# Final RMS norm: gain applied as the transposes land, and the closing scale split between VectorE and ScalarE

A Trainium2 kernel in raw Bass, reviewed for correctness before it was run.

## The reference

~~~python
import math
import jax
import jax.numpy as jnp
from jax import lax
import numpy as np
D_MODEL = 1024
BATCH = 1
SEQ = 256
DEPTH = 1
HEAD_DIM = 64
N_MOBA_HEADS = 4
MOBA_BLOCK = 256
MOBA_TOPK = 3
MOBA_Q_CHUNK = 32
N_DIFF_HEADS = 4
DIFF_HEAD_DIM = 32
DIFF_Q_BLOCK = 128
N_POOL_GROUPS = 4
POOL_GROUP = 64
POOL_WINDOWS = (2, 4, 8, 16)
N_DSA_HEADS = 4
N_IDX_HEADS = 4
IDX_HEAD_DIM = 32
DSA_TOPK = 256
DSA_Q_CHUNK = 64
N_BRANCHES = 4
BRANCH_WIDTH = 256
D_FF = 4 * D_MODEL
N_ALIBI_HEADS = N_MOBA_HEADS + N_DIFF_HEADS + N_DSA_HEADS
NORM_EPS = 1e-6
NEG_INF = -1e30
MOBA_W = N_MOBA_HEADS * HEAD_DIM
DIFF_W = N_DIFF_HEADS * 2 * DIFF_HEAD_DIM
POOL_W = N_POOL_GROUPS * POOL_GROUP
DSA_W = N_DSA_HEADS * HEAD_DIM
IDX_Q_W = N_IDX_HEADS * IDX_HEAD_DIM
IN_SPLITS = (MOBA_W, MOBA_W, MOBA_W, DIFF_W, DIFF_W, DIFF_W, POOL_W,
             DSA_W, DSA_W, DSA_W, IDX_Q_W, IDX_HEAD_DIM, N_IDX_HEADS)
IN_PROJ_WIDTH = 3 * MOBA_W + 3 * DIFF_W + POOL_W + 3 * DSA_W + IDX_Q_W + IDX_HEAD_DIM + N_IDX_HEADS
kernel_name = 'hybrid_gated_moba_diff_pool_dsa'
def rms_norm(x, g):
    xf = x.astype(jnp.float32)
    y = xf * lax.rsqrt(jnp.mean(xf * xf, axis=-1, keepdims=True) + NORM_EPS)
    return (y * g.astype(jnp.float32)).astype(x.dtype)
def alibi_slopes():
    n = N_ALIBI_HEADS
    return jnp.asarray(2.0 ** (-8.0 * np.arange(1, n + 1) / n), dtype=jnp.float32)
def _chunks(fn, seq, size):
    starts = jnp.arange(seq // size, dtype=jnp.int32) * size
    out = jnp.moveaxis(lax.map(fn, starts), 0, 1)
    return out.reshape((out.shape[0], seq) + out.shape[3:])
def moba_attention(q, k, v, slopes):
    B, S, H, Dh = q.shape
    f32 = jnp.float32
    q, k, v = q.astype(f32), k.astype(f32), v.astype(f32)
    n_blk = -(-S // MOBA_BLOCK)
    pad = ((0, 0), (0, n_blk * MOBA_BLOCK - S), (0, 0), (0, 0))
    kp, vp = jnp.pad(k, pad), jnp.pad(v, pad)
    kb = kp.reshape(B, n_blk, MOBA_BLOCK, H, Dh).transpose(0, 3, 1, 2, 4)
    vb = vp.reshape(B, n_blk, MOBA_BLOCK, H, Dh).transpose(0, 3, 1, 2, 4)
    k_mean = kb.mean(axis=3)
    n_sel = min(MOBA_TOPK, n_blk)
    scale = Dh ** -0.5
    blk_ids = jnp.arange(n_blk)
    offs = jnp.arange(MOBA_BLOCK)
    b_ix = jnp.arange(B)[:, None, None, None]
    h_ix = jnp.arange(H)[None, None, :, None]
    m = slopes[None, None, :, None]
    def chunk(start):
        qc = lax.dynamic_slice_in_dim(q, start, MOBA_Q_CHUNK, axis=1)
        t = start + jnp.arange(MOBA_Q_CHUNK)
        cur = start // MOBA_BLOCK
        gate = jnp.einsum('bqhd,bhnd->bqhn', qc, k_mean)
        gate = jnp.where(blk_ids < cur, gate, NEG_INF)
        _, sel = lax.top_k(gate, n_sel)
        kg = kb[b_ix, h_ix, sel]
        vg = vb[b_ix, h_ix, sel]
        s_sel = jnp.einsum('bqhd,bqhnkd->bqhnk', qc, kg) * scale
        pos_sel = sel[..., None] * MOBA_BLOCK + offs
        dist_sel = (t[None, :, None, None, None] - pos_sel).astype(f32)
        s_sel = jnp.where((sel < cur)[..., None], s_sel - m[..., None] * dist_sel, NEG_INF)
        k_own = lax.dynamic_slice_in_dim(kp, cur * MOBA_BLOCK, MOBA_BLOCK, axis=1)
        v_own = lax.dynamic_slice_in_dim(vp, cur * MOBA_BLOCK, MOBA_BLOCK, axis=1)
        s_own = jnp.einsum('bqhd,bkhd->bqhk', qc, k_own) * scale
        dist_own = (t[:, None] - (cur * MOBA_BLOCK + offs)[None, :]).astype(f32)[None, :, None, :]
        s_own = jnp.where(dist_own >= 0, s_own - m * dist_own, NEG_INF)
        s_all = jnp.concatenate([s_sel.reshape(B, MOBA_Q_CHUNK, H, n_sel * MOBA_BLOCK), s_own], axis=-1)
        p = jax.nn.softmax(s_all, axis=-1)
        p_sel = p[..., :n_sel * MOBA_BLOCK].reshape(B, MOBA_Q_CHUNK, H, n_sel, MOBA_BLOCK)
        p_own = p[..., n_sel * MOBA_BLOCK:]
        return (jnp.einsum('bqhnk,bqhnkd->bqhd', p_sel, vg)
                + jnp.einsum('bqhk,bkhd->bqhd', p_own, v_own))
    return _chunks(chunk, S, MOBA_Q_CHUNK)
def diff_attention(q, k, v, slopes, lam, lambda_init, subln_g):
    B, S, H, _, dh = q.shape
    f32 = jnp.float32
    q, k, v = q.astype(f32), k.astype(f32), v.astype(f32)
    scale = dh ** -0.5
    s_pos = jnp.arange(S)
    m = slopes[:, None, None, None]
    def block(start):
        qb = lax.dynamic_slice_in_dim(q, start, DIFF_Q_BLOCK, axis=1)
        t = start + jnp.arange(DIFF_Q_BLOCK)
        dist = (t[:, None] - s_pos[None, :]).astype(f32)
        s = jnp.einsum('bqhmd,bshmd->bhmqs', qb, k) * scale
        s = jnp.where(dist >= 0, s - m * dist, NEG_INF)
        p = jax.nn.softmax(s, axis=-1)
        a = p[:, :, 0] - lam * p[:, :, 1]
        return jnp.einsum('bhqs,bshe->bqhe', a, v)
    o = _chunks(block, S, DIFF_Q_BLOCK)
    o = o * lax.rsqrt(jnp.mean(o * o, axis=-1, keepdims=True) + NORM_EPS) * subln_g
    return o * (1.0 - lambda_init)
def pool_mixer(u, w_pool, pool_scale):
    B, S, _ = u.shape
    uf = u.astype(jnp.float32)
    cs = jnp.cumsum(uf, axis=1)
    t = jnp.arange(S)
    outs = []
    for g, w in enumerate(POOL_WINDOWS):
        c_g = cs[..., g * POOL_GROUP:(g + 1) * POOL_GROUP]
        lower = jnp.pad(c_g[:, :S - w], ((0, 0), (w, 0), (0, 0)))
        cnt = jnp.minimum(t + 1, w).astype(jnp.float32)[None, :, None]
        outs.append((c_g - lower) / cnt - uf[..., g * POOL_GROUP:(g + 1) * POOL_GROUP])
    d = jnp.stack(outs, axis=2)
    y = jnp.einsum('bsgc,gce->bsge', d, w_pool).reshape(B, S, POOL_W)
    return (y * pool_scale).astype(u.dtype)
def dsa_attention(q, k, v, iq, ik, iw, slopes):
    B, S, H, Dh = q.shape
    f32 = jnp.float32
    q, k, v = q.astype(f32), k.astype(f32), v.astype(f32)
    iq, ik = iq.astype(f32), ik.astype(f32)
    iw = iw.astype(f32) * N_IDX_HEADS ** -0.5
    n_sel = min(DSA_TOPK, S // 4)
    s_pos = jnp.arange(S)
    b_ix = jnp.arange(B)[:, None, None]
    m = slopes[None, None, :, None]
    def chunk(start):
        qc = lax.dynamic_slice_in_dim(q, start, DSA_Q_CHUNK, axis=1)
        iqc = lax.dynamic_slice_in_dim(iq, start, DSA_Q_CHUNK, axis=1)
        iwc = lax.dynamic_slice_in_dim(iw, start, DSA_Q_CHUNK, axis=1)
        t = start + jnp.arange(DSA_Q_CHUNK)
        rel = jax.nn.relu(jnp.einsum('bqhd,bsd->bqhs', iqc, ik) * IDX_HEAD_DIM ** -0.5)
        score = jnp.einsum('bqhs,bqh->bqs', rel, iwc)
        score = jnp.where(s_pos[None, None, :] <= t[None, :, None], score, NEG_INF)
        _, sel = lax.top_k(score, n_sel)
        kg = k[b_ix, sel]
        vg = v[b_ix, sel]
        dist = (t[None, :, None] - sel).astype(f32)[:, :, None, :]
        s = jnp.einsum('bqhd,bqnhd->bqhn', qc, kg) * Dh ** -0.5
        s = jnp.where(dist >= 0, s - m * dist, NEG_INF)
        p = jax.nn.softmax(s, axis=-1)
        return jnp.einsum('bqhn,bqnhd->bqhd', p, vg)
    return _chunks(chunk, S, DSA_Q_CHUNK)
def hybrid_layer(x, c_act, layer, slopes, w_ada, b_ada, norm1_g, w_in, diff_lambda, diff_subln_g,
                 w_pool, pool_scale, w_gate, b_gate, w_branch, w_out, norm2_g, w_ff1, w_ff2):
    B, S, D = x.shape
    f32 = jnp.float32
    mod = (c_act @ w_ada + b_ada)[:, None, :]
    sh1, sc1, g1, sh2, sc2, g2 = jnp.split(mod, 6, axis=-1)
    h = rms_norm(x, norm1_g) * (1.0 + sc1) + sh1
    proj = h @ w_in
    offsets = np.cumsum(IN_SPLITS)[:-1].tolist()
    aq, ak, av, bq, bk, bv, pu, dq, dk, dv, iq, ik, iw = jnp.split(proj, offsets, axis=-1)
    slopes_a, slopes_b, slopes_d = slopes[0::3], slopes[1::3], slopes[2::3]
    y_a = moba_attention(aq.reshape(B, S, N_MOBA_HEADS, HEAD_DIM), ak.reshape(B, S, N_MOBA_HEADS, HEAD_DIM),
                         av.reshape(B, S, N_MOBA_HEADS, HEAD_DIM), slopes_a).reshape(B, S, MOBA_W)
    lambda_init = 0.8 - 0.6 * math.exp(-0.3 * layer)
    lq1, lk1, lq2, lk2 = diff_lambda.astype(f32)
    lam = jnp.exp(jnp.sum(lq1 * lk1)) - jnp.exp(jnp.sum(lq2 * lk2)) + lambda_init
    qk_shape = (B, S, N_DIFF_HEADS, 2, DIFF_HEAD_DIM)
    y_b = diff_attention(bq.reshape(qk_shape), bk.reshape(qk_shape),
                         bv.reshape(B, S, N_DIFF_HEADS, 2 * DIFF_HEAD_DIM), slopes_b, lam, lambda_init,
                         diff_subln_g.astype(f32)).reshape(B, S, DIFF_W)
    y_c = pool_mixer(pu, w_pool, pool_scale)
    y_d = dsa_attention(dq.reshape(B, S, N_DSA_HEADS, HEAD_DIM), dk.reshape(B, S, N_DSA_HEADS, HEAD_DIM),
                        dv.reshape(B, S, N_DSA_HEADS, HEAD_DIM), iq.reshape(B, S, N_IDX_HEADS, IDX_HEAD_DIM),
                        ik, iw, slopes_d).reshape(B, S, DSA_W)
    terms = []
    for i, y in enumerate((y_a, y_b, y_c, y_d)):
        gate = jax.nn.sigmoid((h @ w_gate[i] + b_gate[i]).astype(f32))
        terms.append(gate * (y.astype(x.dtype) @ w_branch[i]))
    merged = (terms[0] + terms[1] + terms[2] + terms[3]).astype(x.dtype)
    x = x + g1 * (merged @ w_out)
    h2 = rms_norm(x, norm2_g) * (1.0 + sc2) + sh2
    ff = jnp.square(jax.nn.relu(h2 @ w_ff1)) @ w_ff2
    return x + g2 * ff
def setup_inputs(seed: int = 0) -> dict:
    key = jax.random.key(seed)
    ks = jax.random.split(key, 20)
    D = D_MODEL
    def nrm(k, shape, scale):
        return jax.random.normal(k, shape, jnp.float32) * scale
    return {
        'x': nrm(ks[0], (BATCH, SEQ, D), 1.0),
        'c': nrm(ks[1], (BATCH, D), 1.0),
        'w_ada': nrm(ks[2], (DEPTH, D, 6 * D), 0.5 * D ** -0.5),
        'b_ada': nrm(ks[3], (DEPTH, 6 * D), 0.02),
        'norm1_g': 1.0 + nrm(ks[4], (DEPTH, D), 0.02),
        'w_in': nrm(ks[5], (DEPTH, D, IN_PROJ_WIDTH), D ** -0.5),
        'diff_lambda': nrm(ks[6], (DEPTH, 4, DIFF_HEAD_DIM), 0.1),
        'diff_subln_g': 1.0 + nrm(ks[7], (DEPTH, 2 * DIFF_HEAD_DIM), 0.02),
        'w_pool': nrm(ks[8], (DEPTH, N_POOL_GROUPS, POOL_GROUP, POOL_GROUP), POOL_GROUP ** -0.5),
        'pool_scale': 1.0 + nrm(ks[9], (DEPTH, POOL_W), 0.1),
        'w_gate': nrm(ks[10], (DEPTH, N_BRANCHES, D, D), D ** -0.5),
        'b_gate': nrm(ks[11], (DEPTH, N_BRANCHES, D), 0.02),
        'w_branch': nrm(ks[12], (DEPTH, N_BRANCHES, BRANCH_WIDTH, D), BRANCH_WIDTH ** -0.5),
        'w_out': nrm(ks[13], (DEPTH, D, D), D ** -0.5),
        'norm2_g': 1.0 + nrm(ks[14], (DEPTH, D), 0.02),
        'w_ff1': nrm(ks[15], (DEPTH, D, D_FF), D ** -0.5),
        'w_ff2': nrm(ks[16], (DEPTH, D_FF, D), D_FF ** -0.5),
        'final_norm_g': 1.0 + nrm(ks[17], (D,), 0.02),
    }
def reference(x, c, w_ada, b_ada, norm1_g, w_in, diff_lambda, diff_subln_g, w_pool, pool_scale,
              w_gate, b_gate, w_branch, w_out, norm2_g, w_ff1, w_ff2, final_norm_g):
    slopes = alibi_slopes()
    c_act = jax.nn.silu(c)
    for l in range(DEPTH):
        x = hybrid_layer(x, c_act, l, slopes, w_ada[l], b_ada[l], norm1_g[l], w_in[l], diff_lambda[l],
                         diff_subln_g[l], w_pool[l], pool_scale[l], w_gate[l], b_gate[l], w_branch[l],
                         w_out[l], norm2_g[l], w_ff1[l], w_ff2[l])
    return rms_norm(x, final_norm_g)
_drawn_inputs = setup_inputs
def setup_inputs(seed=0):
    import zlib
    import numpy as np
    out = dict(_drawn_inputs(seed))
    spreads = {}
    factors = {'norm1_g': 4.557,
     'diff_lambda': 8.0,
     'diff_subln_g': 53.653,
     'pool_scale': 3.74,
     'b_gate': 8.0,
     'norm2_g': 19.935,
     'final_norm_g': 24.362}
    for name, (base, spread) in spreads.items():
        noise = np.random.default_rng([zlib.crc32(name.encode()), seed]).standard_normal(out[name].shape)
        drawn = base * np.exp(spread * noise) if base else spread * noise
        out[name] = jnp.asarray(drawn.astype(out[name].dtype))
    for name, factor in factors.items():
        out[name] = (out[name] * factor).astype(out[name].dtype)
    return out
~~~

## The kernel before

This version passed the check below.

Parts that the change does not touch are left out, as marked.

~~~python
import math
from contextlib import ExitStack
import numpy as np
import concourse.bass as bass
from concourse import mybir
P = 128
SEQ = 256
DM = 1024
KT = DM // P
TT = SEQ // P
SC = 256
SLAB = KT * SC
NP = DM // SC
DFF = 4 * DM
NH = 4
HD = 64
DHD = 32
IDXW = NH * DHD + DHD + NH
TOPK = SEQ // 4
EPS = 1e-6
NEG = -1e30
TAKEN = -3e38
LAMBDA_INIT = 0.8 - 0.6 * math.exp(-0.3 * 0)
WINDOWS = (2, 4, 8, 16)
PAD = 16
N_SLOPES = 3 * NH
RAW = 3
SPL = 4
LEAD = 3
# ... lines 30 to 33 left out
ALU = mybir.AluOpType
ACT = mybir.ActivationFunctionType
AX = mybir.AxisListType.X
COL = {}
# ... lines 38 to 42 left out
PROJ = ["idx", "dq", "dk", "aq", "ak", "av", "bq", "bk", "bv", "pu", "dv"]
MIXERS = ["a", "c", "b", "d"]
W = [("proj", n, 0) for n in PROJ]
# ... lines 46 to 48 left out
NW = len(W)
J = {w: j for j, w in enumerate(W)}
JP = {n: J[("proj", n, 0)] for n in PROJ}
GRING = 3
G = []
# ... lines 54 to 57 left out
EMPTY = {}
USES = [0] * GRING
# ... lines 60 to 68 left out
ADA = list(range(4, 24))
ADA0 = 4
ADA_GROUP = {j: ADA0 + i for i, j in enumerate((6, 9, 12, 14, 17, 18, 21, 22, 23, 26, 27, 28))}
ORDER = [("ada", 0), ("ada", 1), ("w", 0), ("ada", 2), ("ada", 3)] + [("w", j) for j in range(1, LEAD)]
# ... lines 73 to 77 left out
POS = {x: s for s, x in enumerate(ORDER)}
NORD = len(ORDER)
FADA = ADA0 + len(ADA_GROUP)
FF_SLABS = 2 * NP
FF_ALL = FF_SLABS + 1
assert FF_ALL % RAW == 0 and FF_SLABS % SPL == 0
VROW = {"c": 0, "b_ada": 8, "norm1": 56, "norm2": 64, "b_gate": 72, "pool": 104}
NVEC = 106
# ... lines 86 to 94 left out
def build(nc, x, c, w_ada, b_ada, norm1_g, w_in, diff_lambda, diff_subln_g, w_pool, pool_scale,
          w_gate, b_gate, w_branch, w_out, norm2_g, w_ff1, w_ff2, final_norm_g, out):
    with ExitStack() as ctx:
        def sb(name, shape, dt=F32):
            return ctx.enter_context(nc.sbuf_tensor(name, shape, dt))
        def over(name, at, shape):
            return nc.alloc_sbuf_tensor_at(name, shape, F32R, offset=at)
        def sem(name):
            return ctx.enter_context(nc.semaphore(name))
# ... lines 104 to 122 left out
        NB = NH * (P + SEQ)
# ... lines 124 to 127 left out
        g_lo = over("g_lo", big_at + 4 * KT * SEQ, [P, KT, SEQ])
        gf = big[:, 0:DM]
        scratch = sb("scratch", [P, 2 * NB])
        prob, probT = scratch[:, 0:NB], scratch[:, NB:2 * NB]
# ... lines 132 to 137 left out
        tg = sb("tg", [P, NP, 2 * SEQ])
        x_nat = tg[:, :, :].rearrange("p a b -> p (a b)").rearrange("p (t d) -> p t d", t=TT)
        prod = sb("prod", [P, 2, 2 * SEQ])
        merged = sb("merged", [P, KT * SEQ])
        xn = merged[:, :].rearrange("p (t s) -> p t s", s=SEQ)
        acc = sb("acc", [P, 2, 2, SC])
        win = sb("win", [P, 2, PAD + SEQ])
# ... lines 145 to 165 left out
        top8 = sb("top8", [P, 2, 8])
        iw = sb("iw", [P, TT, NH])
        smax = sb("smax", [P, 8])
        nmax = sb("nmax", [P, 8])
        rsum = sb("rsum", [P, 8])
        rinv = sb("rinv", [P, 8])
        rs = sb("rs", [P, 4, 8])
        bank = [ctx.enter_context(nc.psum_tensor(f"bank{b}", [P, 512], F32)) for b in range(3)]
        att = ctx.enter_context(nc.psum_tensor("att", [P, 3, 512], F32))
        adab = ctx.enter_context(nc.psum_tensor("adab", [P, 512], F32))
        misc = ctx.enter_context(nc.psum_tensor("misc", [P, 512], F32))
        attf = att[:, :, :].rearrange("p b n -> p (b n)")
        accb = [att[:, 0, :], att[:, 1, :], att[:, 2, :], misc[:, :]]
        natb = [bank[0][:, :], bank[1][:, :], bank[2][:, :], adab[:, :]]
        raw_landed = [sem(f"raw_landed{i}") for i in range(RAW)]
        x_landed = sem("x_landed")
# ... lines 182 to 188 left out
        small_landed = sem("small_landed")
        gf_landed = sem("gf_landed")
        out_landed = sem("out_landed")
        consts_ready = sem("consts_ready")
# ... lines 193 to 201 left out
        th_ready = sem("th_ready")
        lam_ready = sem("lam_ready")
        ada_acc = sem("ada_acc")
        ada_sum = sem("ada_sum")
        ada_read = sem("ada_read")
        ada_step = sem("ada_step")
        hin_hi = sem("hin_hi")
        hin = sem("hin")
        hi_done = sem("hi_done")
        slab_done = sem("slab_done")
        slab_used = sem("slab_used")
        branch_out = sem("branch_out")
        bank_read = [sem(f"bank_read{b}") for b in range(GRING)]
        att_ready = sem("att_ready")
        att_read = sem("att_read")
        misc_ready = sem("misc_ready")
        misc_read = sem("misc_read")
        rel_ready = sem("rel_ready")
        bias_ready = sem("bias_ready")
        sel_ready = sem("sel_ready")
        dbias_ready = sem("dbias_ready")
        shift_ready = sem("shift_ready")
        prob_ready = sem("prob_ready")
        probT_ready = sem("probT_ready")
        y_ready = sem("y_ready")
        d_ready = sem("d_ready")
        yhi_ready = sem("yhi_ready")
        yb_ready = sem("yb_ready")
        gate_ready = sem("gate_ready")
        prod_ready = sem("prod_ready")
        added = sem("added")
        mhi_ready = sem("mhi_ready")
        m_ready = sem("m_ready")
        x2_ready = sem("x2_ready")
        f_hi_ready = sem("f_hi_ready")
        f_ready = sem("f_ready")
        f_sq = sem("f_sq")
        x3_ready = sem("x3_ready")
        nat_ready = sem("nat_ready")
        nat_sq = sem("nat_sq")
        o_ready = sem("o_ready")
        act_step = sem("act_step")
        dve_step = sem("dve_step")
        pool_step = sem("pool_step")
        pe_step = sem("pe_step")
        def slab_source(what):
            if what[0] == "ada":
                q = ADA[what[1]]
                return w_ada[0, :, q * SC:(q + 1) * SC].rearrange("(k p) n -> p k n", p=P)
            kind, name, n = W[what[1]]
            if kind == "proj":
                width = IDXW if name == "idx" else SC
                return w_in[0, :, COL[name]:COL[name] + width].rearrange("(k p) n -> p k n", p=P)
            if kind == "gate":
                return w_gate[0, "abcd".index(name), :, n * SC:(n + 1) * SC].rearrange("(k p) n -> p k n", p=P)
            if kind == "branch":
                return w_branch[0, "abcd".index(name)].rearrange("(k p) n -> p k n", p=P)
            return w_out[0, :, n * SC:(n + 1) * SC].rearrange("(k p) n -> p k n", p=P)
        def raw_view(s, k, n):
            return raw[:, s % RAW, 0:k * n].rearrange("p (k n) -> p k n", k=k)
        def split_view(t, j, k=KT):
            return t[:, j % SPL, :].rearrange("p (k n) -> p k n", k=k)
        def landed(eng, s, chunks=0):
            eng.wait_ge(raw_landed[s % RAW], chunks * (16 * FF_ALL // RAW) + 16 * (s // RAW + 1))
        def bank_empty(eng, g):
            kind, n = EMPTY[g]
            eng.wait_ge({"bank": bank_read[g % GRING], "prod": prod_ready, "x2": x2_ready}[kind], n)
        def S0(h):
            return slice(h * P, (h + 1) * P)
        def S1(h):
            return slice(NH * P + h * SEQ, NH * P + (h + 1) * SEQ)
        MISC = ["vec", "shift", "iwT", "iw", "pv_a", "yt_a", "pv_b0", "pool", "pv_b1", "yt_b", "pv_d", "yt_d"]
        ATT = [("idx", 1), ("s_a", 1), ("t_a", 2), ("s_b0", 1), ("t_b0", 2), ("s_b1", 1),
               ("t_b1", 2), ("s_d", 1), ("t_d", 2)]
        attn = [n for n, _ in ATT]
        SOFT = ["a", "b0", "b1", "d"]
        YS = ["a", "c", "b", "d"]
        def misc_n(name):
            return MISC.index(name)
        def att_reads_before(name):
            return sum(r for _, r in ATT[:attn.index(name)])
        block = ctx.enter_context(nc.Block())
        @block.sync
        def _(sp):
            def rows(name, src):
                n = src.shape[0]
                sp.dma_start(vec[VROW[name]:VROW[name] + n, :], src).then_inc(vec_landed, 16)
            rows("c", c[0].rearrange("(r n) -> r n", n=P))
            rows("b_ada", b_ada[0].rearrange("(r n) -> r n", n=P))
            rows("norm1", norm1_g[0].rearrange("(r n) -> r n", n=P))
            rows("norm2", norm2_g[0].rearrange("(r n) -> r n", n=P))
            rows("b_gate", b_gate[0].rearrange("i (r n) -> (i r) n", n=P))
            rows("pool", pool_scale[0].rearrange("(r n) -> r n", n=P))
            sp.dma_start(x_nat, x[0].rearrange("(t p) d -> p t d", p=P)).then_inc(x_landed, 16)
            for s, what in enumerate(ORDER):
                if what[0] == "ada" and what[1] < NP:
                    i = what[1]
                    src = w_ada[0, :, i * SC:(i + 1) * SC].rearrange("(k p) n -> p k n", p=P)
                    sp.dma_start(shift_w[i], src).then_inc(shift_landed[i], 16)
                if s >= RAW:
                    sp.wait_ge(slab_done, s - RAW + 1)
                src = slab_source(what)
                sp.dma_start(raw_view(s, src.shape[1], src.shape[2]), src).then_inc(raw_landed[s % RAW], 16)
            with sp.Fori(0, DFF // DM) as ch:
                for k in range(FF_ALL):
                    s = NORD + k
                    sp.wait_ge(slab_done, ch * FF_ALL + (s - RAW + 1))
                    if k < NP:
                        src = w_ff1[0, :, bass.ts(ch * NP + k, SC)]
                    elif k == NP:
                        src = w_ada[0, :, bass.ts(ch + ADA[FADA], SC)]
                    else:
                        src = w_ff2[0, bass.ts(ch, DM), (k - NP - 1) * SC:(k - NP) * SC]
                    sp.dma_start(raw_view(s, KT, SC), src.rearrange("(k p) n -> p k n", p=P))\
                      .then_inc(raw_landed[s % RAW], 16)
            for t in range(TT):
                sp.wait_ge(o_ready, 2 * (t + 1))
                sp.dma_start(out[0, t * P:(t + 1) * P, :], merged[:, t * DM:(t + 1) * DM]).then_inc(out_landed, 16)
            sp.wait_ge(out_landed, 16 * TT)
        @block.gpsimd
        def _(pool):
            step = Count(pool_step)
            def settle(ins):
                step.inc(ins)
                pool.wait_ge(pool_step, step.n)
            settle(nc.gpsimd.memset(ident[:, :], 0.0))
            nc.gpsimd.affine_select(out=ident[:, :], in_=ident[:, :], compare_op=ALU.not_equal, fill=1.0, base=0,
                                    pattern=[[-1, P]], channel_multiplier=1).then_inc(consts_ready, 1)
            nc.gpsimd.memset(eps[:, :], EPS)
            nc.gpsimd.memset(zeros[:, :], 0.0)
            nc.gpsimd.memset(ones[:, :], 1.0).then_inc(consts_ready, 1)
            for t, lo, n in ((0, 0, P), (1, P, SEQ)):
                settle(nc.gpsimd.iota(causal[:, lo:lo + n], [[1, n]], base=-t * P, channel_multiplier=-1,
                                      allow_small_or_imprecise_dtypes=True))
                last = nc.gpsimd.affine_select(out=causal[:, lo:lo + n], in_=causal[:, lo:lo + n],
                                               compare_op=ALU.is_ge, fill=NEG, base=t * P, pattern=[[-1, n]],
                                               channel_multiplier=1)
            last.then_inc(consts_ready, 1)
            settle(nc.gpsimd.iota(icnt[:, :, :], [[0, 2], [1, SEQ]], base=1, channel_multiplier=0,
                                  allow_small_or_imprecise_dtypes=True))
            for g, wd in enumerate(WINDOWS):
                r = slice(HD * (g % 2), HD * (g % 2) + HD)
                settle(nc.gpsimd.tensor_scalar(icnt[r, g // 2, :], icnt[r, g // 2, :], float(wd), None, ALU.min))
            nc.gpsimd.memset(wpool[:, :, :], 0.0).then_inc(consts_ready, 1)
            nc.gpsimd.memset(win[:, :, 0:PAD], 0.0).then_inc(consts_ready, 1)
            pool.wait_ge(rstd_ready, 1)
            nc.gpsimd.tensor_tensor(xn, xT[:, :, :], rstd[:, :].unsqueeze(1).broadcast_to([P, KT, SEQ]),
                                    ALU.mult).then_inc(xn_ready, 1)
            pool.wait_ge(row_ready, 1)
            nc.gpsimd.memset(uT[:, :, 0:PAD], 0.0).then_inc(consts_ready, 1)
            pool.wait_ge(sel_ready, 1)
            pool.wait_ge(bias_ready, 3)
            for lo, n, at in ((0, P, 0), (P, SEQ, NH * P)):
                b = bias[2][:, at:at + NH * n].rearrange("p (h n) -> p h n", h=NH)
                last = nc.gpsimd.tensor_tensor(b, b, score[:, lo:lo + n].unsqueeze(1).broadcast_to([P, NH, n]), ALU.add)
            last.then_inc(dbias_ready, 1)
            for i in range(NP, NP * len(MIXERS)):
                n = i % NP
                pool.wait_ge(prod_ready, i + 1)
                m = merged[:, n * 2 * SEQ:(n + 1) * 2 * SEQ]
                if i >= 2 * NP:
                    pool.wait_ge(added, i - 2 * NP + 1)
# ... lines 364 to 368 left out
        def _(act):
# ... lines 370 to 397 left out
            act.wait_ge(ss_ready, 1)
            nc.scalar.activation(root[:, 0:2], attf[:, 0:2], ACT.Sqrt, bias=eps[:, 0:1], scale=1.0 / DM)\
                .then_inc(root_ready, 1)
            def hi(j):
# ... lines 402 to 480 left out
            for j in range(NW + 1):
# ... lines 482 to 527 left out
                if j == NW - NP:
                    nc.scalar.activation(root[:, 3:4], eps[:, 0:1], ACT.Sqrt)
                    for n in range(NP):
                        act.wait_ge(added, NP * (len(MIXERS) - 2) + n + 1)
                        nc.scalar.mul(g_hi[:, 2 * n:2 * n + 2, :],
                                      merged[:, n * 2 * SEQ:(n + 1) * 2 * SEQ].rearrange("p (t s) -> p t s", t=2),
                                      0.5).then_inc(mhi_ready, 1)
                if j > NW - NP:
                    n = j - 1 - (NW - NP)
                    act.wait_ge(x2_ready, n + 1)
                    nc.scalar.activation(sq[:, 2 * n:2 * n + 2, :], xT[:, 2 * n:2 * n + 2, :], ACT.Square)\
                        .then_inc(sq_ready, 1)
                if j == NW - NP and j + LEAD < NW:
                    hi(j + LEAD)
                elif j + LEAD >= NW and j + LEAD - NW < NP - 1:
                    hi_ff(j + LEAD - NW, 0)
            act.wait_ge(ss_ready, 2)
            nc.scalar.activation(root[:, 0:2], attf[:, 0:2], ACT.Sqrt, bias=eps[:, 0:1], scale=1.0 / DM)\
                .then_inc(root_ready, 1)
            for k in range(KT):
                act.wait_ge(xn_ready, 2 + k)
                nc.scalar.activation(h_hi[:, k, :], xn[:, k, :], ACT.Identity, bias=mod[:, 24 + k:25 + k],
                                     scale=aff[:, 1, k:k + 1]).then_inc(hin_hi, 1)
            hi_ff(NP - 1, 0)
            act.dma_start(gf, final_norm_g.partition_broadcast(P)).then_inc(gf_landed, 16)
            def chunk(ch, last_chunk):
                for k in range(NP):
                    b = k % 2
                    act.wait_ge(slab_used, ch * FF_SLABS + (NW + k + 1))
                    nc.scalar.activation(tg[:, k, :], bank[b][:, :], ACT.Relu).then_inc(bank_read[b], 1)
                    act.wait_ge(bank_read[b], ch * 2 + (USES[b] + k // 2 + 1))
                    nc.scalar.activation(f_hi[:, 2 * k:2 * k + 2, :],
                                         tg[:, k, :].rearrange("p (t s) -> p t s", t=2), ACT.Square).then_inc(f_hi_ready, 1)
                    hi_ff(NP + k, ch)
                if not last_chunk:
                    for k in range(NP):
                        hi_ff(k, ch + 1)
            with act.Fori(0, DFF // DM - 1) as ch:
                chunk(ch, False)
            chunk(DFF // DM - 1, True)
            for half in range(2):
                for t in range(TT):
                    act.wait_ge(nat_ready, 2 * half + t + 1)
                    nc.scalar.activation(scratch[:, (2 * half + t) * 512:(2 * half + t + 1) * 512], natb[2 * t + half], ACT.Square,
                                         accum_out=rsum[:, 2 * t + half:2 * t + half + 1]).then_inc(nat_sq, 1)
            act.wait_ge(rstd_ready, 3)
            nc.scalar.activation(rinv[:, 0:2], nmax[:, 0:2], ACT.Sqrt, bias=eps[:, 0:1], scale=1.0 / DM)\
                .then_inc(root_ready, 1)
        @block.vector
        def _(dve):
            step = Count(dve_step)
            def settle(ins):
                step.inc(ins)
                dve.wait_ge(dve_step, step.n)
            V = nc.vector
            dve.wait_ge(vec_ready, 1)
            V.tensor_copy(vT[:, :], misc[:, 0:NVEC]).then_inc(vt_ready, 1)
            dve.wait_ge(vt_ready, 1)
            V.tensor_scalar(hgate[:, :], vT[:, VROW["b_gate"]:VROW["b_gate"] + NH * KT], 0.5, None, ALU.mult)\
             .then_inc(misc_read, 1)
            dve.wait_ge(th_ready, 1)
            settle(V.scalar_tensor_tensor(cact[:, 1, :], cact[:, 0, :], 1.0, vT[:, 0:KT], ALU.add, ALU.mult))
            V.tensor_scalar(cact[:, 0, :], cact[:, 1, :], 0.5, None, ALU.mult).then_inc(cact_ready, 1)
            dve.wait_ge(cact_ready, 1)
            def spread(n):
                dve.wait_ge(root_ready, n)
                settle(V.reciprocal(root[:, 0:2], root[:, 0:2]))
                for t in range(TT):
                    last = V.tensor_scalar(yn[:, t * P:(t + 1) * P], ident[:, :], root[:, t:t + 1], None, ALU.mult)
                last.then_inc(diag_ready, 1)
                dve.wait_ge(wide_ready, n)
                V.tensor_copy(rstd[:, :], attf[:, 0:SEQ]).then_inc(rstd_ready, 1)
            def ada_chain(a, s, ch=0, par=None):
                par = a % 2 if par is None else par
                landed(dve, s, ch)
                if a >= 2:
                    dve.wait_ge(ada_sum, ch + (a - 1 if a < FADA else a))
                r = raw_view(s, KT, SC)
                for k in range(KT):
                    o = acc[:, par, k % 2, :]
                    if k < 2:
                        ins = V.tensor_scalar(o, r[:, k, :], cact[:, 0, k:k + 1], None, ALU.mult)
                    else:
                        dve.wait_ge(ada_step, ch * KT + (KT * a + k - 1))
                        ins = V.scalar_tensor_tensor(o, r[:, k, :], cact[:, 0, k:k + 1], o, ALU.mult, ALU.add)
                    ins.then_inc(ada_step, 1)
                dve.wait_ge(ada_step, ch * KT + KT * (a + 1))
                V.tensor_tensor(acc[:, par, 0, :], acc[:, par, 0, :], acc[:, par, 1, :], ALU.add)\
                 .then_inc(slab_done, 1)
# ... lines 617 to 675 left out
            V.reduce_sum(lams[:, 0:2], yn[:, 0:2 * DHD].rearrange("p (i n) -> p i n", i=2), AX).then_inc(lam_ready, 1)
            settle(V.tensor_scalar(subg[:, :], subg[:, :], 1.0 - LAMBDA_INIT, None, ALU.mult))
            def lo_ff(k, ch):
                j = NW + k
# ... lines 680 to 683 left out
            def shift(name, i, scale):
# ... lines 685 to 689 left out
                for h in range(NH):
                    V.tensor_tensor_reduce(out=prob[:, S0(h)], in0=attf[:, S0(h)], in1=bias[i][:, S0(h)], scale=1.0,
                                           scalar=-3e38, op0=ALU.add, op1=ALU.max, accum_out=smax[:, h:h + 1])
                    last = V.tensor_tensor_reduce(out=prob[:, S1(h)], in0=attf[:, S1(h)], in1=bias[i][:, S1(h)], scale=1.0,
                                                  scalar=-3e38, op0=ALU.add, op1=ALU.max,
                                                  accum_out=smax[:, NH + h:NH + h + 1])
                n = att_reads_before("s_" + name) + 1
                last.then_inc(att_read, 1)
                dve.wait_ge(att_read, n)
                V.tensor_scalar(nmax[:, :], smax[:, :], -scale, None, ALU.mult).then_inc(shift_ready, 1)
            def invert(name):
                dve.wait_ge(prob_ready, SOFT.index(name) + 1)
                settle(V.reciprocal(rinv[:, :], rsum[:, :]))
            def keep_probT(name):
                dve.wait_ge(att_ready, attn.index("t_" + name) + 1)
# ... lines 705 to 743 left out
            def gated(jb, n):
# ... lines 745 to 751 left out
                if i == 0:
                    dst = merged[:, n * 2 * SEQ:(n + 1) * 2 * SEQ]
                else:
                    dst = prod[:, n % 2, :]
# ... lines 756 to 761 left out
            for j in range(NW + 1):
# ... lines 763 to 778 left out
                if j == 2:
                    dve.wait_ge(misc_ready, misc_n("iw"))
                    V.tensor_scalar(iw[:, :, :], misc[:, 0:TT * NH].rearrange("p (t h) -> p t h", t=TT),
                                    NH ** -0.5, None, ALU.mult).then_inc(misc_read, 1)
                    dve.wait_ge(misc_read, misc_n("iw") + 1)
                    dve.wait_ge(att_read, 1)
# ... lines 785 to 796 left out
                if j == 7:
                    invert("a")
                    settle(V.reciprocal(icnt[:, :, :], icnt[:, :, :]))
                if j == 8:
                    keep_probT("a")
                if j == 9:
                    dve.wait_ge(misc_ready, misc_n("pv_a"))
                    V.tensor_tensor(heads(yn[:, :]), heads(misc[:, :]), wide(rinv[:, :]), ALU.mult).then_inc(misc_read, 1)
                    shift("b0", 1, DHD ** -0.5)
                if j == 10:
# ... lines 807 to 814 left out
                if j == 12:
                    dve.wait_ge(misc_ready, misc_n("pv_b0"))
                    V.tensor_tensor(heads(prod[:, 0, :]), heads(misc[:, :]), wide(rinv[:, :]), ALU.mult)\
                     .then_inc(misc_read, 1)
                    shift("b1", 1, DHD ** -0.5)
                    dve.wait_ge(th_ready, 2)
                    settle(V.tensor_tensor(lams[:, 4:5], lams[:, 2:3], lams[:, 3:4], ALU.subtract))
                    settle(V.tensor_scalar(lams[:, 5:6], lams[:, 4:5], LAMBDA_INIT, None, ALU.add))
                if j == 13:
                    y_lo_of("c", "pool")
                    invert("b1")
                    settle(V.tensor_scalar(rs[:, 0, :], rinv[:, :], lams[:, 5:6], None, ALU.mult))
                if j == 14:
                    keep_probT("b1")
# ... lines 829 to 837 left out
                if j == 20:
                    dve.wait_ge(misc_ready, misc_n("pv_d"))
                    V.tensor_tensor(heads(yn[:, :]), heads(misc[:, :]), wide(rinv[:, :]), ALU.mult).then_inc(misc_read, 1)
                if j == 23:
                    y_lo_of("d", "yt_d")
                if j == NW - NP:
                    for n in range(NP):
                        dve.wait_ge(mhi_ready, n + 1)
                        V.scalar_tensor_tensor(g_lo[:, 2 * n:2 * n + 2, :].rearrange("p t s -> p (t s)"),
                                               merged[:, n * 2 * SEQ:(n + 1) * 2 * SEQ], 0.5,
                                               g_hi[:, 2 * n:2 * n + 2, :].rearrange("p t s -> p (t s)").bitcast(F32),
                                               ALU.mult, ALU.subtract).then_inc(m_ready, 1)
# ... lines 850 to 864 left out
                if j == 16:
                    settle(V.tensor_scalar(rs[:, 2, :].bitcast(I32), rs[:, 1, :].bitcast(I32), -0.5, float(0x5F3759DF),
                                           ALU.mult, ALU.add))
                    settle(V.tensor_scalar(rs[:, 1, :], rs[:, 1, :], -0.5, None, ALU.mult))
                    for _ in range(4):
                        settle(V.tensor_tensor(rs[:, 3, :], rs[:, 2, :], rs[:, 2, :], ALU.mult))
                        settle(V.tensor_tensor(rs[:, 3, :], rs[:, 3, :], rs[:, 1, :], ALU.mult))
                        settle(V.scalar_tensor_tensor(rs[:, 2, :], rs[:, 3, :], 1.5, rs[:, 2, :], ALU.add, ALU.mult))
                if j == 17:
                    settle(V.tensor_tensor(heads(yn[:, :]), heads(yn[:, :]), wide(rs[:, 2, :]), ALU.mult))
                    V.tensor_tensor(heads(yn[:, :]), heads(yn[:, :]), subg[:, :].unsqueeze(1).broadcast_to([P, 8, HD]),
                                    ALU.mult).then_inc(y_ready, 1)
            spread(2)
            for k in range(KT):
                h_lo_of(k, 1)
            lo_ff(NP - 1, 0)
            ada_chain(FADA, NORD + NP, 0, 0)
            def chunk(ch, last_chunk):
                for k in range(NP):
                    b = k % 2
                    dve.wait_ge(bank_read[b], ch * 2 + (USES[b] + k // 2 + 1))
                    V.tensor_tensor(prod[:, b, :], tg[:, k, :], tg[:, k, :], ALU.mult).then_inc(f_sq, 1)
                    dve.wait_ge(f_sq, ch * NP + (k + 1))
                    dve.wait_ge(f_hi_ready, ch * NP + (k + 1))
                    V.tensor_tensor(f_lo[:, 2 * k:2 * k + 2, :].rearrange("p t s -> p (t s)"), prod[:, b, :],
                                    f_hi[:, 2 * k:2 * k + 2, :].rearrange("p t s -> p (t s)").bitcast(F32), ALU.subtract)\
                     .then_inc(f_ready, 1)
                    lo_ff(NP + k, ch)
                if not last_chunk:
                    for k in range(NP):
                        lo_ff(k, ch + 1)
                        if k == 2:
                            ada_keep(FADA, ch)
                    ada_chain(FADA, NORD + NP, ch + 1, 0)
                else:
                    ada_keep(FADA, ch)
            with dve.Fori(0, DFF // DM - 1) as ch:
                chunk(ch, False)
            chunk(DFF // DM - 1, True)
            dve.wait_ge(ada_read, len(ADA))
            for n in range(NP):
                dve.wait_ge(slab_used, NW + FF_SLABS * (DFF // DM - 1) + NP + n + 1)
                for t in range(2):
                    k = 2 * n + t
                    last = V.scalar_tensor_tensor(xT[:, k, :], accb[n][:, t * SEQ:(t + 1) * SEQ], mod[:, 40 + k:41 + k],
                                                  xT[:, k, :], ALU.mult, ALU.add)
                last.then_inc(x3_ready, 1)
            dve.wait_ge(nat_sq, 4)
            V.tensor_tensor(nmax[:, 0:2], rsum[:, 0:4:2], rsum[:, 1:4:2], ALU.add).then_inc(rstd_ready, 1)
            dve.wait_ge(root_ready, 3)
            settle(V.reciprocal(smax[:, 0:2], rinv[:, 0:2]))
            dve.wait_ge(gf_landed, 16)
            for t in range(TT):
                for half in range(2):
                    V.scalar_tensor_tensor(merged[:, t * DM + half * 512:t * DM + (half + 1) * 512], natb[2 * t + half],
                                           smax[:, t:t + 1], gf[:, half * 512:(half + 1) * 512], ALU.mult, ALU.mult)\
                     .then_inc(o_ready, 1)
        @block.tensor
        def _(pe):
            T = nc.tensor
            rows_done = Count(pe_step)
            def use_misc(name):
                if misc_n(name) > 0:
                    pe.wait_ge(misc_read, misc_n(name))
            def use_att(name):
                if att_reads_before(name) > 0:
                    pe.wait_ge(att_read, att_reads_before(name))
            pe.wait_ge(consts_ready, 1)
            pe.wait_ge(vec_landed, 16 * 6)
            T.transpose(misc[:, 0:NVEC], vec[0:NVEC, :], ident[0:NVEC, 0:NVEC]).then_inc(vec_ready, 1)
            pe.wait_ge(x_landed, 16)
            for b in range(NP):
                dst = bank[b][:, :] if b < 3 else attf[:, 512:1024]
                for k in (2 * b, 2 * b + 1):
                    for t in range(TT):
                        o = (k % 2) * SEQ + t * P
                        last = T.transpose(dst[:, o:o + P], x_nat[:, t, k * P:(k + 1) * P], ident[:, :])
                last.then_inc(xt_ready, 1)
            def sum_squares(first):
                for k in range(KT):
                    pe.wait_ge(sq_ready, 1 if first else 2 + k // 2)
                    for t in range(TT):
                        last = T.matmul(attf[:, t:t + 1], sq[:, k, t * P:(t + 1) * P], ones[:, 0:1],
                                        start=(k == 0 and t == 0), stop=(k == KT - 1), skip_group_check=True)
                last.then_inc(ss_ready, 1)
            def spread(n):
                pe.wait_ge(diag_ready, n)
                for t in range(TT):
                    last = T.matmul(attf[:, t * P:(t + 1) * P], ones[:, :], yn[:, t * P:(t + 1) * P], start=True, stop=True)
                last.then_inc(wide_ready, 1)
            def ada_total(a, ch=0, par=None):
                par = a % 2 if par is None else par
                pe.wait_ge(ada_acc_sem(a)[0], ada_acc_sem(a, ch)[1])
                if a >= 1:
                    pe.wait_ge(ada_read, ch + a)
                for t in range(2):
                    last = T.matmul(adab[:, t:t + 1], acc[:, par, 0, t * P:(t + 1) * P], ones[:, 0:1],
# ... lines 962 to 997 left out
            def use_bank(g):
                if g >= GRING:
                    bank_empty(pe, g - GRING)
                return bank[g % GRING]
            def project_T(j, xs, wait_x=None):
                pe.wait_ge(slab_done, POS[("w", j)] + 1)
                o = use_bank(G[j])
                wh, wl = split_view(w_hi, j), split_view(w_lo, j)
                for k in range(KT):
                    if wait_x is not None:
                        wait_x(k)
                    for t in range(2):
# ... lines 1010 to 1013 left out
            def project(j):
                pe.wait_ge(slab_done, POS[("w", j)] + 1)
                o = use_bank(G[j])
                wh, wl = split_view(w_hi, j), split_view(w_lo, j)
                for t in range(TT):
                    for k in range(KT):
                        tok = slice(t * P, (t + 1) * P)
# ... lines 1021 to 1042 left out
            def weigh(name, v):
                use_misc("pv_" + name)
                pe.wait_ge(att_read, att_reads_before("t_" + name) + 2)
                pt = probT.rearrange("p (i h q) -> p i h q", i=3, h=NH)
                for t in range(TT):
                    for h in range(NH):
                        o = misc[:, t * SC + h * HD:t * SC + (h + 1) * HD]
# ... lines 1050 to 1056 left out
            def transpose_y(user):
                use_misc(user)
                for f in range(2):
                    for t in range(TT):
                        last = T.transpose(misc[:, f * SEQ + t * P:f * SEQ + (t + 1) * P],
                                           yn[:, t * SC + f * P:t * SC + (f + 1) * P], ident[:, :])
# ... lines 1063 to 1067 left out
            for j, (kind, name, n) in enumerate(W):
                if kind == "proj":
                    if name in ("av", "bv", "dv"):
                        project(j)
                    else:
                        project_T(j, h, (lambda k: pe.wait_ge(hin, k + 1)) if j == 0 else None)
                elif kind == "gate":
                    project_T(j, h)
# ... lines 1076 to 1088 left out
                else:
                    project_T(j, merged_parts, (lambda k: pe.wait_ge(m_ready, k // 2 + 1)) if n == 0 else None)
                if j == 0:
                    use_misc("iwT")
# ... lines 1093 to 1096 left out
                if j == 1:
                    use_misc("iw")
                    for t in range(TT):
                        last = T.transpose(misc[:, t * NH:(t + 1) * NH], iwT[:, t * P:(t + 1) * P], ident[0:NH, 0:NH])
                    last.then_inc(misc_ready, 1)
# ... lines 1102 to 1153 left out
            def chunk(ch):
# ... lines 1155 to 1168 left out
                for k in range(NP):
# ... lines 1170 to 1180 left out
                    if k == 1:
                        ada_total(FADA, ch, 0)
            with pe.Fori(0, DFF // DM) as ch:
                chunk(ch)
            pe.wait_ge(ada_read, len(ADA))
            for n in range(NP):
                pe.wait_ge(x3_ready, n + 1)
                for t in range(TT):
                    for k in (2 * n, 2 * n + 1):
                        o = (k % 4) * P
                        last = T.transpose(natb[2 * t + n // 2][:, o:o + P], xT[:, k, t * P:(t + 1) * P], ident[:, :])
                    if n % 2 == 1:
                        last.then_inc(nat_ready, 1)
_INS = ["x", "c", "w_ada", "b_ada", "norm1_g", "w_in", "diff_lambda", "diff_subln_g", "w_pool", "pool_scale",
        "w_gate", "b_gate", "w_branch", "w_out", "norm2_g", "w_ff1", "w_ff2", "final_norm_g"]
def kernel(**inputs):
# ... lines 1197 to 1200 left out
    for name in _INS:
        a = np.ascontiguousarray(inputs[name])
        arrays[f"in_{name}"] = a
        args.append(nc.dram_tensor(f"in_{name}", a.shape, mybir.dt.from_np(a.dtype), kind="ExternalInput").ap())
    args.append(nc.dram_tensor("out_x", (1, SEQ, DM), F32, kind="ExternalOutput").ap())
# ... lines 1206 to 1209 left out
~~~

## The change

The tail of the kernel shortens its serial path. While ScalarE squares the transposed rows for the last RMS norm, VectorE multiplies the same rows by the final gain `gf` into `merged`, so only the per-row factor 1/rms remains once the statistic is known. That factor is then applied in place by both engines, VectorE on token tile 0 and ScalarE on token tile 1. Each half has its own `o_ready` semaphore, so the output DMA of tile 0 starts as soon as its half is finished, and that of tile 1 once both halves are.

~~~diff
--- before.py
+++ after.py
@@ -238,9 +238,11 @@
         f_sq = sem("f_sq")
         x3_ready = sem("x3_ready")
         nat_ready = sem("nat_ready")
         nat_sq = sem("nat_sq")
-        o_ready = sem("o_ready")
+        gained = sem("gained")
+        inv_ready = sem("inv_ready")
+        o_ready = [sem(f"o_ready{t}") for t in range(TT)]
         act_step = sem("act_step")
         dve_step = sem("dve_step")
         pool_step = sem("pool_step")
         pe_step = sem("pe_step")
@@ -314,9 +316,9 @@
                         src = w_ff2[0, bass.ts(ch, DM), (k - NP - 1) * SC:(k - NP) * SC]
                     sp.dma_start(raw_view(s, KT, SC), src.rearrange("(k p) n -> p k n", p=P))\
                       .then_inc(raw_landed[s % RAW], 16)
             for t in range(TT):
-                sp.wait_ge(o_ready, 2 * (t + 1))
+                sp.wait_ge(o_ready[t], 1)
                 sp.dma_start(out[0, t * P:(t + 1) * P, :], merged[:, t * DM:(t + 1) * DM]).then_inc(out_landed, 16)
             sp.wait_ge(out_landed, 16 * TT)
         @block.gpsimd
         def _(pool):
@@ -572,8 +574,11 @@
                                          accum_out=rsum[:, 2 * t + half:2 * t + half + 1]).then_inc(nat_sq, 1)
             act.wait_ge(rstd_ready, 3)
             nc.scalar.activation(rinv[:, 0:2], nmax[:, 0:2], ACT.Sqrt, bias=eps[:, 0:1], scale=1.0 / DM)\
                 .then_inc(root_ready, 1)
+            act.wait_ge(gained, 1)
+            act.wait_ge(inv_ready, 1)
+            nc.scalar.mul(merged[:, DM:2 * DM], merged[:, DM:2 * DM], smax[:, 1:2]).then_inc(o_ready[1], 1)
         @block.vector
         def _(dve):
             step = Count(dve_step)
             def settle(ins):
@@ -908,18 +913,22 @@
                     k = 2 * n + t
                     last = V.scalar_tensor_tensor(xT[:, k, :], accb[n][:, t * SEQ:(t + 1) * SEQ], mod[:, 40 + k:41 + k],
                                                   xT[:, k, :], ALU.mult, ALU.add)
                 last.then_inc(x3_ready, 1)
+            dve.wait_ge(gf_landed, 16)
+            for half in range(2):
+                for t in range(TT):
+                    dve.wait_ge(nat_ready, 2 * half + t + 1)
+                    last = V.tensor_tensor(merged[:, t * DM + half * 512:t * DM + (half + 1) * 512], natb[2 * t + half],
+                                           gf[:, half * 512:(half + 1) * 512], ALU.mult)
+            last.then_inc(gained, 1)
             dve.wait_ge(nat_sq, 4)
             V.tensor_tensor(nmax[:, 0:2], rsum[:, 0:4:2], rsum[:, 1:4:2], ALU.add).then_inc(rstd_ready, 1)
             dve.wait_ge(root_ready, 3)
-            settle(V.reciprocal(smax[:, 0:2], rinv[:, 0:2]))
-            dve.wait_ge(gf_landed, 16)
-            for t in range(TT):
-                for half in range(2):
-                    V.scalar_tensor_tensor(merged[:, t * DM + half * 512:t * DM + (half + 1) * 512], natb[2 * t + half],
-                                           smax[:, t:t + 1], gf[:, half * 512:(half + 1) * 512], ALU.mult, ALU.mult)\
-                     .then_inc(o_ready, 1)
+            V.reciprocal(smax[:, 0:2], rinv[:, 0:2]).then_inc(inv_ready, 1)
+            dve.wait_ge(inv_ready, 1)
+            dve.wait_ge(gained, 1)
+            V.tensor_scalar(merged[:, 0:DM], merged[:, 0:DM], smax[:, 0:1], None, ALU.mult).then_inc(o_ready[0], 1)
         @block.tensor
         def _(pe):
             T = nc.tensor
             rows_done = Count(pe_step)
~~~

## The check

The check is the build for the chip, then a run in the instruction-level simulator with its race detector on. The run must end, and the outputs must be finite and agree with the reference within bounds. The ways it can end:

A. it passes
B. a data race: two accesses to the same memory (SBUF, PSUM or DRAM) that nothing orders, a PSUM bank conflict among them
C. a semaphore race: a wait that different increments can meet, or an increment or clear that is not ordered with a wait and can change what the wait sees
D. deadlock or hang: instructions wait on each other for ever, whether the build finds the cycle, the simulator stops, or the run times out
E. NaN or inf turns up in an output or on the way
F. wrong values: finite, but they differ from the reference by more than the check allows
G. a read of memory that was never written or still holds another tile's data, or an access out of bounds
H. the build refuses the kernel: no space, an operand or instruction that the hardware rules do not allow, or a check of the builder such as low-precision accumulation
I. the chip stops the program with an error

## The review, before the run

**PSUM banks `natb` (bank0, bank1, bank2, adab).** PE writes them by transpose. It raises `nat_ready` to 1, 2, 3, 4 for natb[0], natb[2], natb[1], natb[3]. The formula `2 * half + t + 1` matches this order, so no reader runs ahead of PE. PE's later writes go to other banks than those already released.

The readers are the doubtful part. ScalarE runs `activation(..., natb[2 * t + half], ACT.Square, ...)` after `act.wait_ge(nat_ready, 2 * half + t + 1)`. The new VectorE loop reads the same `natb[2 * t + half]` after `dve.wait_ge(nat_ready, 2 * half + t + 1)`. Both engines visit the banks in the same order with the same thresholds.

Formerly VectorE touched `natb` only after `dve.wait_ge(nat_sq, 4)`, when all four squares were complete. That wait now stands after the new loop. Nothing else orders the two streams: ScalarE does not wait on `gained` until later, and VectorE does not wait on `nat_sq` before its reads.

The Trainium skill's PSUM page says any two different engines on one bank and 32-partition quadrant collide, a ScalarE read with a VectorE read included. Both accesses here cover all 128 partitions and all 512 columns of one bank.

The overlap is likely in time as well. PE starts these transposes after its last feed-forward matmuls. VectorE then has little more than the last x3 update left, while PE still has six transposes before `nat_ready` reaches 1. Both engines can therefore wake on the same increment. Four bank pairs are exposed. The bytes are only read, so an overlap check that ignores read pairs would stay silent.

**`merged`.** Its earlier use as `xn` ended before the feed-forward loop. ScalarE's reads of it precede its `f_hi_ready` increments, which VectorE has waited for. The new products are published by `last.then_inc(gained, 1)` on the fourth instruction. The three before it are on the same in-order engine, a pattern the passing version uses widely (`last.then_inc(diag_ready, 1)`). Both in-place scalings wait for `gained` and cover disjoint halves. Safe.

**`smax`.** The reciprocal raises `inv_ready`, and both consumers wait for 1. This replaces `settle` correctly.

**`gf`.** `dve.wait_ge(gf_landed, 16)` now precedes the first read. The DMA was issued before the feed-forward loop, and the last use of the buffer is unchanged in kind. Safe.

**`rsum`, `nmax`, `rinv`.** The chain `nat_sq` 4, `rstd_ready` 3, `root_ready` 3 is unchanged.

**Semaphore counts.** `gained`, `inv_ready`, `o_ready[0]` and `o_ready[1]` each get one increment and are waited for at 1. None is inside a loop. The change adds three semaphores net. `out_landed` still reaches 32.

**Deadlock.** VectorE needs `nat_ready` 4, PE needs `x3_ready` 4, and VectorE has already issued all four. ScalarE's final multiply waits on VectorE work that depends on ScalarE only through its earlier work, such as the squares and the root. There is no cycle.

**Operands.** `tensor_tensor` has one PSUM input and one SBUF input, both fp32 and 512 wide. `nc.scalar.mul` with a `[P, 1]` operand is an ordinary per-partition activation scale. In-place operands overlap exactly.

**Numerics.** The order becomes (x·g)·r instead of (x·r)·g, a rounding difference only. The squares still use the ungained rows.

**Least trust:** the VectorE multiply by `gf` reading `natb` beside ScalarE's `ACT.Square`. Everything else closes. A single `dve.wait_ge(nat_sq, 2 * half + t + 1)` before each multiply would order the pairs and keep most of the overlap.

Chances: A 36%, B 56%, C 1%, D 1%, E 1%, F 1%, G 1%, H 2%, I 1%.

Forecast: B.

## The result

The version failed with a data race.

~~~text
PsumBankConflict: PSUM bank conflict (core 0): Activation READ(bank0) and the earlier DVE READ(bank0) both use PSUM bank 0, partitions 0-31, and nothing orders them: the earlier instruction is DVE instruction #572 and engine Activation is only synchronized with DVE instructions through #567. Two engines may not access one 2048-byte PSUM bank within the same 32-partition quadrant at the same time, reads included and whether or not their bytes overlap (here partitions 0-127 on DVE and 0-127 on Activation): the bank is one single-ported RAM per partition and the hardware does not arbitrate. On trn2 the NEFF runs to completion and NRT reports TRAINIUM_NC_ERROR_TYPE_PSUM_COLLISION (NRT_EXEC_COMPLETED_WITH_ERR, code 1004), a colliding read can return corrupted data and a colliding Activation or DVE write is mostly dropped; measured for every pairing of a PE write, an Activation read or write and a DVE read or write in one block, clean across quadrants and across banks. Order the two with a semaphore wait, or put them on different banks. (neuron-cc's scheduler fences such pairs, in a pass concourse does not run; Tile serializes the accesses to each PSUM bank.)
Prior Instruction I-1917 : DVE TensorTensor wait:S[nat_ready]>=1 out=[dt.float32@merged_set:[[2048, 128], [1, 512]]] in=[dt.float32@bank0_set:[[512, 128], [1, 512]], dt.float32@big_set:[[4608, 128], [1, 512]]] op=AluOpType.mult 
Current Instruction I-851 : ACT Activation wait:S[nat_ready]>=1 out=[dt.float32@scratch_set:[[3072, 128], [1, 512]], dt.float32@rsum_set:[[8, 128], [1, 1]]] in=[dt.float32@bank0_set:[[512, 128], [1, 512]], 0, 1, 0] func=ActivationFunctionType.Square  update:S[nat_sq]++1
~~~

## The repair

A later version passed the same check. Against the failing version:

~~~diff
--- before.py
+++ after.py
@@ -911,19 +911,19 @@
                 dve.wait_ge(slab_used, NW + FF_SLABS * (DFF // DM - 1) + NP + n + 1)
                 for t in range(2):
                     k = 2 * n + t
                     last = V.scalar_tensor_tensor(xT[:, k, :], accb[n][:, t * SEQ:(t + 1) * SEQ], mod[:, 40 + k:41 + k],
                                                   xT[:, k, :], ALU.mult, ALU.add)
                 last.then_inc(x3_ready, 1)
             dve.wait_ge(gf_landed, 16)
             for half in range(2):
                 for t in range(TT):
-                    dve.wait_ge(nat_ready, 2 * half + t + 1)
+                    dve.wait_ge(nat_sq, 2 * half + t + 1)
                     last = V.tensor_tensor(merged[:, t * DM + half * 512:t * DM + (half + 1) * 512], natb[2 * t + half],
                                            gf[:, half * 512:(half + 1) * 512], ALU.mult)
             last.then_inc(gained, 1)
             dve.wait_ge(nat_sq, 4)
             V.tensor_tensor(nmax[:, 0:2], rsum[:, 0:4:2], rsum[:, 1:4:2], ALU.add).then_inc(rstd_ready, 1)
             dve.wait_ge(root_ready, 3)
             V.reciprocal(smax[:, 0:2], rinv[:, 0:2]).then_inc(inv_ready, 1)
             dve.wait_ge(inv_ready, 1)
             dve.wait_ge(gained, 1)
~~~

## Why

**The fault.** In the failing version, ScalarE and VectorE both read the four PSUM banks in `natb`, and both are released by the same semaphore. ScalarE runs `act.wait_ge(nat_ready, 2 * half + t + 1)` and then squares `natb[2 * t + half]`. The new VectorE loop runs `dve.wait_ge(nat_ready, 2 * half + t + 1)` and multiplies the same `natb[2 * t + half]` by `gf`.

`nat_ready` comes from PE. It orders each reader after the transposes, but does not order the two readers against each other. The version before the change had that order, because VectorE first read `natb` after `dve.wait_ge(nat_sq, 4)`, when all four squares were done. The change moved the reads above that line and left the wait behind them.

**How the message arises.** The first pair is `half = 0`, `t = 0`, which is `natb[0]`, that is `bank[0]`. The report shows both instructions with `wait:S[nat_ready]>=1`, a VectorE `TensorTensor` and a ScalarE `Activation` with `func=Square`. Both read `bank0` over 128 partitions and 512 columns.

The numbers in the report can be counted out:

- PE raises `nat_ready` to 1 in its trip `n = 1`, after `pe.wait_ge(x3_ready, n + 1)`, that is `x3_ready` at 2.
- VectorE raises `x3_ready` to 2 on its last update of trip `n = 1`. So ScalarE, through PE, is ordered after that update.
- After it VectorE issues two updates for `n = 2`, two for `n = 3`, then the multiply. That is five instructions, if waits are not counted.

This fits "DVE instruction #572" against "only synchronized with DVE instructions through #567".

**The repair.** One line changes: `dve.wait_ge(nat_ready, 2 * half + t + 1)` becomes `dve.wait_ge(nat_sq, 2 * half + t + 1)`. ScalarE raises `nat_sq` once on each Square, in the same bank order: `natb[0]`, `natb[2]`, `natb[1]`, `natb[3]`. Value 1 therefore means that the read of `natb[0]` is complete, value 2 that of `natb[2]`, and so on.

The wait on PE is not lost. Each Square has itself waited for `nat_ready`, so `nat_sq` implies that the transposes have landed.

This is a cure and not a silencing, since the two reads of one bank now happen one after the other. ScalarE may still square the next bank while VectorE multiplies the last one, because they are different banks. The later `dve.wait_ge(nat_sq, 4)` is now already met when it is reached.

**Not involved.** `gained`, `inv_ready`, the split of `o_ready` into two semaphores, the earlier `gf_landed` wait and the two in-place scalings are unchanged in the version that passed.

**Not settled.** The report states that nothing orders the two reads; it does not say whether they overlapped in simulated time. It names only `bank0`. By the code the other three pairs were unordered in the same way, but they are not run separately. What the repair costs in time is not shown.

## On a chip

Yes, whenever the two reads overlap in time: the Trainium skill's PSUM page reports that a ScalarE read against a VectorE read of one bank and quadrant raised the collision error (status 1004) on every execute measured, with mostly wrong data for the colliding readers. The wrong values would enter the row statistic or the gained rows, and so the output. How often the overlap would occur in this kernel on a chip is not run.

## The review in hindsight

The review named the fault, the four banks and the letter. The deciding step was to ask what orders the two readers of `natb` against each other, and to answer "Formerly VectorE touched `natb` only after `dve.wait_ge(nat_sq, 4)`", a wait that "now stands after the new loop". The fix it proposed, `dve.wait_ge(nat_sq, 2 * half + t + 1)`, has the same wait as the repair that passed; the repair puts it in place of the `nat_ready` wait.

One supporting step was an estimate of time that the waits do not prove. It said that VectorE "has little more than the last x3 update left, while PE still has six transposes before `nat_ready` reaches 1". Six transposes is the right count, and the estimate is plausible: PE reaches them after its feed-forward loop, while VectorE's trip `n` waits on `slab_used` only for its own slab, so earlier trips can be finished by then. The waits alone guarantee less: at the point where `nat_ready` can reach 1, only the trips through `n = 1` are known to be finished, which leaves up to four updates before the first multiply.

So simultaneous wake-up was not shown, and the forecast did not need it: the missing order alone was enough. The 36% on A appears to rest on the possibility that the check ignores pairs of reads, a possibility the review raised and left open.

## What to carry to other kernels

When a PSUM reader is moved earlier, list every other engine that reads or writes the same bank, and find the wait that orders the two accesses. A shared wait on the producer orders each reader after the write but not against each other, and in PSUM an unordered pair of reads by two engines in one bank and quadrant is a conflict. Here, waiting on the other reader's completion count, bank by bank, restored the order and still left the engines free to work on different banks.
